# A change to a kernel

A Trainium2 kernel in raw Bass. Each change is traced through the code before it is run; then its result is given, and at the end why.

## The inputs

From the reference program:

~~~python
D_MODEL = 1024
BATCH = 1
SEQ = 256
DEPTH = 1
DEC_BATCH = 8
DEC_SEQ = 4
PAST_LEN = 2048
PAGE_SIZE = 128
POOL_WINDOWS = (2, 4, 8, 16)
POOL_GROUPS = len(POOL_WINDOWS)
POOL_GROUP_DIM = 128
POOL_DIM = POOL_GROUPS * POOL_GROUP_DIM
POOL_BUF = max(POOL_WINDOWS) - 1
N_HEADS = 8
HEAD_DK = 128
HEAD_DV = 128
QK_DIM = N_HEADS * HEAD_DK
V_DIM = N_HEADS * HEAD_DV
CONV_WIDTH = 4
CONV_DIM = 2 * QK_DIM + V_DIM
DELTA_CHUNK = 64
N_GROUPS = 4
EXPERTS_PER_GROUP = 8
N_EXPERTS = N_GROUPS * EXPERTS_PER_GROUP
TOP_K = 2
D_EXPERT = 256
IN_DIM = POOL_DIM + CONV_DIM + 2 * N_HEADS + V_DIM + 2 * D_MODEL
SPLITS = [int(s) for s in np.cumsum([POOL_DIM, CONV_DIM, N_HEADS, N_HEADS, V_DIM, D_MODEL])]
EPS = 1e-6
kernel_name = 'hybrid_pool_gdn_hmoe_step'
_drawn_inputs = setup_inputs
def setup_inputs(seed: int = 0) -> dict:
    key = jax.random.key(seed)
    ks = jax.random.split(key, 28)
    f32 = jnp.float32
    L = DEPTH
    def nrm(k, shape, scale):
        return jax.random.normal(k, shape, f32) * scale
    dt = jax.random.uniform(ks[11], (L, N_HEADS), f32, 0.001, 0.1)
    return {
        'x_prompt': nrm(ks[0], (BATCH, SEQ, D_MODEL), 1.0),
        'x_sample': nrm(ks[1], (DEC_BATCH, DEC_SEQ, D_MODEL), 1.0),
        'cache_pool': nrm(ks[2], (L, DEC_BATCH, POOL_BUF, POOL_DIM), 1.0),
        'cache_conv': nrm(ks[3], (L, DEC_BATCH, CONV_WIDTH - 1, CONV_DIM), 1.0),
        'state_delta': nrm(ks[4], (L, DEC_BATCH, N_HEADS, HEAD_DK, HEAD_DV), 0.3),
        'norm1_w': 1.0 + nrm(ks[5], (L, D_MODEL), 0.02),
        'w_in': nrm(ks[6], (L, D_MODEL, IN_DIM), D_MODEL ** -0.5),
        'w_pool': nrm(ks[7], (L, POOL_GROUPS, POOL_GROUP_DIM, POOL_GROUP_DIM), POOL_GROUP_DIM ** -0.5),
        'pool_scale': 1.0 + nrm(ks[8], (L, POOL_DIM), 0.1),
        'w_conv': nrm(ks[9], (L, CONV_WIDTH, CONV_DIM), CONV_WIDTH ** -0.5),
        'a_log': jnp.log(jax.random.uniform(ks[10], (L, N_HEADS), f32, 1.0, 16.0)),
        'dt_bias': jnp.log(jnp.expm1(dt)),
        'o_norm_w': 1.0 + nrm(ks[12], (L, HEAD_DV), 0.02),
        'w_branch_pool': nrm(ks[13], (L, POOL_DIM, D_MODEL), POOL_DIM ** -0.5),
        'w_branch_delta': nrm(ks[14], (L, V_DIM, D_MODEL), V_DIM ** -0.5),
        'w_out': nrm(ks[15], (L, D_MODEL, D_MODEL), D_MODEL ** -0.5),
        'norm2_w': 1.0 + nrm(ks[16], (L, D_MODEL), 0.02),
        'w_router_group': nrm(ks[17], (L, D_MODEL, N_GROUPS), D_MODEL ** -0.5),
        'b_router_group': nrm(ks[18], (L, N_GROUPS), 0.01),
        'w_router_expert': nrm(ks[19], (L, D_MODEL, N_GROUPS, EXPERTS_PER_GROUP), D_MODEL ** -0.5),
        'b_router_expert': nrm(ks[20], (L, N_GROUPS, EXPERTS_PER_GROUP), 0.01),
        'w_gate': nrm(ks[21], (L, N_EXPERTS, D_MODEL, D_EXPERT), D_MODEL ** -0.5),
        'w_up': nrm(ks[22], (L, N_EXPERTS, D_MODEL, D_EXPERT), D_MODEL ** -0.5),
        'w_down': nrm(ks[23], (L, N_EXPERTS, D_EXPERT, D_MODEL), D_EXPERT ** -0.5),
        'final_norm_w': 1.0 + nrm(ks[24], (D_MODEL,), 0.02),
    }
def setup_inputs(seed=0):
    import zlib
    import numpy as np
    out = dict(_drawn_inputs(seed))
    spreads = {}
    factors = {'b_router_expert': 5.374, 'final_norm_w': 2.856}
    for name, (base, spread) in spreads.items():
        noise = np.random.default_rng([zlib.crc32(name.encode()), seed]).standard_normal(out[name].shape)
        drawn = base * np.exp(spread * noise) if base else spread * noise
        out[name] = __import__('jax').numpy.asarray(drawn.astype(out[name].dtype))
    for name, factor in factors.items():
        out[name] = (out[name] * factor).astype(out[name].dtype)
    return out
~~~

## The kernel

This version passes the check below. Parts that the changes do not touch are left out, as marked.

~~~python
from contextlib import ExitStack
import concourse.bass as bass
from concourse import mybir
F32 = mybir.dt.float32
I32 = mybir.dt.int32
U32 = mybir.dt.uint32
ALU = mybir.AluOpType
ACT = mybir.ActivationFunctionType
AX = mybir.AxisListType
P = 128
D = 1024
KD = D // P
TP = 256
BD, TD = 8, 4
TS = BD * TD
# ... lines 16 to 19 left out
DK = 128
NG = 4
PBUF = 15
CW = 4
NQKV = 3 * H
POOL_C, QKV_C = 0, NG * P
AB_C = QKV_C + NQKV * P
Z_C = AB_C + 2 * H
GATE_C = Z_C + H * P
NE, NGR, EPG = 32, 4, 8
FE = 256
QE = 4
CAP = P // QE
ROUNDS = -(-T // CAP)
QUADS = NE // QE
MORE_MAX = (ROUNDS - 1) * QUADS // 2
FAR = 1.0e6
NEVER = -1.0e30
LOW = -3.0e38
RW = 8 + NE
EPS = 1e-6
SLOT = 8 * 256
RA = 6
PROJ = ([QKV_C + P * c for c in range(NQKV)] + [POOL_C + P * g for g in range(NG)]
        + [Z_C + P * h for h in range(H)] + [GATE_C + P * m for m in range(2 * KD)])
N_V, N_POOL, N_Z, N_GATE, N_PROJ = 2 * H, NQKV, NQKV + NG, NQKV + NG + H, len(PROJ)
IN_ITEMS = N_PROJ // 2
BP_ITEMS, BD_ITEMS, WO_ITEMS = 2, 4, 4
A_ITEMS = IN_ITEMS + BP_ITEMS + BD_ITEMS + WO_ITEMS
ARENA = 50560
CE = CW - 1 + TP
EW = CE + BD * (CW - 1 + TD)
PE0 = PBUF + TP
EPW = PE0 + BD * (PBUF + TD)
NACC = EW - (CW - 1)
RAWC = CE - (CW - 1)
RAWN = EW - RAWC
LEAD_GATES = 9
Z_AHEAD = 2
LATE_GATES = range(N_GATE + LEAD_GATES, N_PROJ)
TILE, HALF = 32, P // 2
BESIDE = 2
N_MERGE, N_YEV = 10, 5
GROUPS = [(c, hg) for c in range(2) for hg in range(2)]
# ... lines 64 to 70 stand in the diff
N_SLOTS = 16
WO_STEPS = [(2, None)] + [(t, j) for t in range(2) for j in range(WO_ITEMS)]
LAST_STEP = len(WO_STEPS) - 1
ORDER = (2, 0, 1)
LOGIT_BANK, RANK_BANK = {2: 6, 0: 7, 1: 6}, {2: 6, 0: 7, 1: 7}
ROW_BANK = (5, 6, 7, 2)
PIECES = [(0, 0), (1, 0), (0, 1), (1, 1), (2, None)]
NY = len(PIECES)
PEEL = 2
FIRST_TURNS, TURN = 1 + NT + 2, 1 + 2 + 1 + NT
def hybrid_step(nc, x_prompt, x_sample, cache_pool, cache_conv, state_delta, norm1_w, w_in, w_pool,
                pool_scale, w_conv, a_log, dt_bias, o_norm_w, w_branch_pool, w_branch_delta, w_out,
                norm2_w, w_router_group, b_router_group, w_router_expert, b_router_expert, w_gate,
                w_up, w_down, final_norm_w, y_prompt, y_sample, new_pool_prompt, new_conv_prompt,
                new_delta_prompt, new_pool_sample, new_conv_sample, new_delta_sample):
    x_rows = [x_prompt[0, 0:P, :], x_prompt[0, P:TP, :], x_sample.rearrange("b t d -> (b t) d")]
    y_rows = [y_prompt[0, 0:P, :], y_prompt[0, P:TP, :], y_sample.rearrange("b t d -> (b t) d")]
    def dram(name, shape, dt=F32):
        return nc.dram_tensor(name, shape, dt, kind="Internal").ap()
    def image(name):
        flat = dram(name, (8 * (16 * 2 * H * P + 16),))
        blocks = flat.rearrange("(m r) -> m r", m=8)[:, 0:16 * 2 * H * P]
        return (flat[0:P * 2 * H * P].rearrange("(p n) -> p n", p=P),
                blocks.rearrange("m (j g i) -> m j g i", j=16, g=2 * H)[:, :, :, 0:16])
    a_image, a_blocks = image("a_image")
    x_image = dram("x_image", (P, 2 * H * TILE))
    with ExitStack() as ctx:
        def sb(name, shape, dt=F32):
            return ctx.enter_context(nc.sbuf_tensor(name, shape, dt))
        def sem(name):
            return ctx.enter_context(nc.semaphore(name))
        ps = [ctx.enter_context(nc.psum_tensor(f"ps{i}", [P, 512], F32)) for i in range(8)]
        arena = sb("arena", [P, ARENA])
        class Cut:
            def __init__(self, at):
                self.at = at
            def take(self, n, parts=P):
                self.at += n
                assert self.at <= ARENA, self.at
                return arena[0:parts, self.at - n:self.at]
        slots = [arena[:, SLOT * i:SLOT * (i + 1)] for i in range(2 * RA)]
        low = Cut(RA * SLOT)
        AT = low.take(2 * H * P).rearrange("p (g i) -> p g i", i=P)
        X = low.take(2 * H * P)
        XT = low.take(2 * H * P).rearrange("p (g i) -> p g i", i=P)
# ... lines 116 to 163 left out
        lower = high.take(TILE)
# ... lines 165 to 180 left out
        kq, vnq = quads(wk.take(2 * P)), quads(wk.take(2 * P))
        vx = rb_room4.rearrange("p (b e) -> p b e", b=BD)
# ... lines 183 to 186 left out
        def by_tile(v, n):
            return v.rearrange("p (g c) -> p g c", c=n)
        Xc, Yt = by_tile(X[:, 0:2 * H * TILE], TILE), by_tile(X[:, 6 * H * TILE:8 * H * TILE], TILE)
        half = by_tile(X[:, 2 * H * TILE:6 * H * TILE], HALF)
        X64, Y64 = half[0:HALF], half[HALF:P]
        XTc = by_tile(arena[:, work0 + 256:work0 + 256 + 2 * H * TILE], TILE)
# ... lines 193 to 272 left out
        state = [v if i < 2 else (v.rearrange("p r h i -> p (r h i)") if i == 2 else v).rearrange("p (b v) -> p b v", b=BD)
                 for i, v in enumerate(homes)]
# ... lines 275 to 295 left out
        S = Sems()
# ... lines 297 to 313 left out
        def _(sp):
# ... lines 315 to 317 left out
            def diagonal_blocks():
# ... lines 319 to 325 left out
                for m in range(8):
                    to = x_image[16 * m:16 * m + 16, :].rearrange("i (g c) -> g i c", c=TILE)
# ... lines 328 to 331 left out
                sp.dma_start(X[:, 0:2 * H * TILE], x_image).then_inc(S["diag"], 16)
            for i in range(A_ITEMS):
# ... lines 334 to 349 left out
                if i == RA + 15:
                    sp.wait_ge(S["memsets"], 1)
                    sp.dma_start(x_image, X[:, 0:2 * H * TILE]).then_inc(S["diag"], 16)
# ... lines 353 to 359 left out
            def gates(q, first, u):
                sp.wait_ge(S["m_gate"], q - 1)
                for e, s in enumerate(ODD_GATES if u else EVEN_GATES):
                    part_load(q, w_gate, first + e, s)
            def ups_downs(q, first):
                sp.wait_ge(S["m_up"], q)
                for e, s in enumerate(UPS):
                    part_load(q, w_up, first + e, s)
                sp.wait_ge(S["m_dn1"], q)
                for e, s in enumerate(DOWNS):
# ... lines 370 to 372 left out
            for e, s in enumerate(EVEN_GATES):
                part_load(0, w_gate, e, s)
            sp.wait_ge(S["bd_dve"], KD)
            for e, s in enumerate(UPS):
                part_load(0, w_up, e, s)
            for e, s in enumerate(DOWNS):
# ... lines 379 to 384 left out
            for e, s in enumerate(ODD_GATES):
# ... lines 386 to 408 left out
        def _(pool):
# ... lines 410 to 435 left out
            link(nc.gpsimd.memset(lower[:, TILE // 2:TILE], 0.0))
            for q in range(7, 0, -1):
                v = lower[:, 0:TILE // 2]
                link(nc.gpsimd.affine_select(out=v, in_=v, compare_op=ALU.is_ge, fill=float(q % 2 == 0), base=-16 * q,
                                             pattern=[[0, TILE // 2]], channel_multiplier=1))
# ... lines 441 to 494 left out
            def row_masks():
                for i, v in enumerate((g_, brk, rqk[:, :, 0:H])):
# ... lines 497 to 500 left out
            def own_columns(j):
                for g in range(SET):
                    for i, c in enumerate((SET * j + g, H + SET * j + g)):
# ... lines 504 to 509 left out
            for h in range(H):
                if h >= 1:
                    pool.wait_ge(S["rows"], h)
                for j, (mask, v) in enumerate(((triU, g_[:, 0:2, h]), (ident, brk[:, 0:2, h]))):
# ... lines 514 to 521 left out
                if h == 2:
                    nc.gpsimd.memset(XT, 0.0).then_inc(S["memsets"], 1)
# ... lines 524 to 526 left out
            nc.gpsimd.memset(X[:, 2 * H * TILE:6 * H * TILE], 0.0).then_inc(S["memsets"], 1)
            pool.wait_ge(S["sub_done"], 1)
            for h in range(H):
                nc.gpsimd.tensor_tensor(state[h], state[h], eGd[:, h, :].unsqueeze(2).to_broadcast([P, BD, P]),
                                        ALU.mult).then_inc(S["sd_mul"], 1)
# ... lines 532 to 544 left out
            for n, (t, j) in enumerate(WO_STEPS):
# ... lines 546 to 560 left out
            for k in range(4):
                v = cf[:, :, k:k + 1] if k < 2 else w12[:, :, k - 2:k - 1]
                for t, m in enumerate(TILES):
# ... lines 564 to 567 left out
        def _(act):
# ... lines 569 to 581 left out
            def load_states(j):
                for h in range(SET * j, SET * j + SET):
                    act.dma_start(state[h], state_delta[0, :, h].rearrange("b k v -> k b v")).then_inc(S[f"s_in{j}"], 16)
# ... lines 585 to 714 left out
                if h == 1:
                    act.wait_ge(S["stage_out"], 16 * 2 * (1 + BD))
                    load_states(1)
            evac(N_Z + Z_AHEAD + H)
            for n in range(N_GATE + 3, N_GATE + LEAD_GATES):
                evac(n)
            def flat(v):
                return v.rearrange("p g c -> p (g c)")
            def inner_copies():
                act.wait_ge(S["merge"], 1)
                act.wait_ge(S["memsets"], 4)
                for i in range(2):
                    own = slice(TILE * i, TILE * i + TILE)
                    nc.scalar.activation(X64[own, :, own], Xc[own], ACT.Copy).then_inc(S["xt_ev"], 1)
            def y_middle():
                act.wait_ge(S["y_pe"], 2)
                for i in (3, 1):
                    own = slice(TILE * i, TILE * i + TILE)
                    nc.scalar.activation(flat(Yt[own]), ps[2][own, :], ACT.Copy).then_inc(S["y_ev"], 1)
            def y_outer():
                act.wait_ge(S["y_pe"], 3)
                nc.scalar.activation(flat(Y64[:, 0:H]), ps[2][HALF:P, :], ACT.Copy).then_inc(S["y_ev"], 1)
            def outer_back():
                act.wait_ge(S["xx_pe"], 3)
                nc.scalar.activation(XT[0:HALF, 0:H, HALF:P], by_tile(ps[3][0:HALF, :], HALF), ACT.Copy,
                                     scale=-1.0).then_inc(S["merge"], 1)
            for i, chained in enumerate((None, inner_copies, y_middle, None, y_outer, outer_back, None)):
                if i != 1 and chained:
                    chained()
                evac(LATE_GATES[i])
                if i == 1:
                    chained()
            def scan_vn(n):
                act.wait_ge(S["vn_pe"], n + 1)
                nc.scalar.activation(vn4, ps[3][:, :], ACT.Copy).then_inc(S["vn_ev"], 1)
            def o_squares(n):
                c, hg = GROUPS[n]
                act.wait_ge(S["o_pe"], n + 1)
                for i in range(SET):
                    h = SET * hg + i
                    nc.scalar.activation(oTok[:, c, h * P:(h + 1) * P], ps[4][:, P * i:P * i + P], ACT.Square,
                                         scale=rqk[:, c, h:h + 1], accum_out=oss[:, c, h:h + 1]).then_inc(S["osq"], 1)
            def o_root(n, v):
                act.wait_ge(S["o_mean"], n + 1)
# ... lines 759 to 765 stand in the diff
            for j in range(2):
                nc.scalar.activation(tmpq[:, j], oq[:, j], ACT.Square, accum_out=oss[:, 2, j:j + 1]).then_inc(S["osq"], 1)
            for n, (c, hg) in enumerate(GROUPS):
                scan_vn(n)
                if n == 0:
                    o_root(0, orr[:, 2, 0:2])
                o_squares(n)
                o_root(n + 1, orr[:, c, SET * hg:SET * hg + SET])
                if n < 2:
                    store_states(range(SET * n, SET * n + SET))
            act.wait_ge(S["s_ev"], len(GROUPS))
            act.dma_start(new_delta_prompt[0, 0].rearrange("h k v -> k h v"), St).then_inc(S["out_dma"], 16)
            act.wait_ge(S["y_done"], N_Y)
            for n in range(2):
                act.dma_start(x2[:, n, :], x_rows[n]).then_inc(S["x_in"], 16)
            for j in range(4):
                act.dma_start(x2s[TS * j:TS * j + TS, :], x_rows[2][:, 256 * j:256 * j + 256]).then_inc(S["x_in"], 16)
            def norm_rows(full_to, packed_to, w, done):
                act.dma_start(full_to, w.partition_broadcast(P)).then_inc(S[done], 16)
                for j in range(4):
                    act.dma_start(packed_to[TS * j:TS * j + TS, :],
                                  w[256 * j:256 * j + 256].partition_broadcast(TS)).then_inc(S[done], 16)
            norm_rows(n2b, n2bs, norm2_w[0], "nb_in")
            def step_square(n):
                t, j = WO_STEPS[n]
                act.wait_ge(S["wo_dve"], n + 1)
                src = x2s if t == 2 else x2[:, t, 256 * j:256 * j + 256]
                nc.scalar.activation(xgT_room[:, 256 * (n % 8):256 * (n % 8) + 256], src, ACT.Square,
                                     accum_out=oss[:, t, 0 if t == 2 else j:(0 if t == 2 else j) + 1]).then_inc(S["wo_sq"], 1)
            def flip_evac(n):
                t, j = WO_STEPS[n]
                act.wait_ge(S["h2_t"], n + 1)
                if t == 2:
                    nc.scalar.activation(h2T[:, :, TP:T].rearrange("p (g c) t -> p c g t", c=2),
                                         ps[2][:, 0:256].rearrange("p (c g t) -> p c g t", c=2, g=4), ACT.Copy).then_inc(S["h2_ev"], 1)
                else:
                    nc.scalar.activation(h2T[:, 2 * j:2 * j + 2, P * t:P * t + P],
                                         ps[2 + n % 2][:, 0:256].rearrange("p (c t) -> p c t", c=2), ACT.Copy).then_inc(S["h2_ev"], 1)
            def root(t):
                act.wait_ge(S["z_dve"], 2 * ORDER.index(t) + 1)
                nc.scalar.activation(rs1[:, t:t + 1], rs1[:, t:t + 1], ACT.Sqrt).then_inc(S["z_root"], 1)
            def scale_rows(t):
                act.wait_ge(S["z_dve"], 2 * ORDER.index(t) + 2)
                act.wait_ge(S["xp_pool"], {2: 1, 0: 5, 1: 9}[t])
# ... lines 810 to 867 left out
            for j, (t, half) in enumerate(PIECES):
                act.wait_ge(S["m_yadd"], end * (2 * NY) + (j + 1 - NY))
                src = x2s if t == 2 else x2[:, t, 512 * half:512 * half + 512]
                n = src.shape[1]
                to = lead[:, t:t + 1] if half == 0 else tail_sq[:, t:t + 1]
# ... lines 873 to 880 left out
        def _(pe):
# ... lines 882 to 924 left out
            def squares_back():
                pe.wait_ge(S["ss_sc"], 1)
                for t, m in enumerate(TILES):
# ... lines 928 to 936 left out
            for n in range(NQKV + 1):
# ... lines 938 to 957 left out
                if n == 3:
                    pe.wait_ge(S["masks"], 2)
                    pe.wait_ge(S["ab_ev"], 1)
                    for t, m in enumerate(TILES):
# ... lines 962 to 1012 left out
            QUAD = [slice(TS * g, TS * g + TS) for g in range(SET)]
            def sample_rows():
                pe.wait_ge(S["decrb"], 3)
                pe.wait_ge(S["wp_ev"], NG)
                for g, own in enumerate(QUAD):
                    mm(ps[7][own, 0:6 * TS], ones[0:TS, 0:TS], rbd[:, g].rearrange("p r j i -> p (r j i)"), start=True, stop=True)
                for h in range(H):
                    j, g = divmod(h, SET)
                    at = 6 * TS + 2 * TS * j
                    last = mm(ps[7][QUAD[g], at:at + 2 * TS].rearrange("p (r t) -> p r t", r=2), qkvT[:, H + h, TP:T],
                              qkvT[:, h:h + H + 1:H, TP:T], start=True, stop=True)
                last.then_inc(S["dec_pe"], 1)
            def sample_tiles(n, at, w, left, right):
                pe.wait_ge(S["decdve"], n)
                for j in range(2):
                    for g, own in enumerate(QUAD):
                        last = mm(ps[7][own, at + w * j:at + w * j + w], left[own, j, :], right(own, j), start=True, stop=True)
                last.then_inc(S["dec_pe"], 1)
            def state_products(j):
                pe.wait_ge(S["newp_ev"], 2)
                pe.wait_ge(S["zb"], j + 1)
                pe.wait_ge(S[f"s_in{j}"], 16 * SET)
                for i in range(2):
                    for b_ in range(BD):
                        for g, own in enumerate(QUAD):
                            at = 2 * P * i + P * j
                            last = mm(ps[2][own, at:at + P], zb[:, g, i, TS * b_:TS * b_ + TS], state[SET * j + g][:, b_, :],
                                      start=(b_ == 0), stop=(b_ == BD - 1))
                last.then_inc(S["sd_pe"], 1)
            def sample_flips():
                pe.wait_ge(S["decdve"], 5)
                for i, c in enumerate((2 * H, H)):
                    for h in range(H):
                        j, g = divmod(h, SET)
                        at = 2 * P * i + P * j
                        last = mm(ps[7][QUAD[g], at:at + P], qkvT[:, c + h, TP:T], ident, start=True, stop=True)
                last.then_inc(S["dec_pe"], 1)
            pe.wait_ge(S["silu"], 3 * NQKV)
            for h in range(H):
                proj(N_Z + Z_AHEAD + h)
                prep(h)
                if h == 0:
                    sample_rows()
                if h == 2:
                    sample_tiles(2, 0, TS, Nq, lambda own, j: ident[own, own])
                if h == 3:
                    sample_tiles(3, 2 * TS, TS, tq, lambda own, j: Nq[own, j, :])
                if h == 4:
                    sample_tiles(4, 0, TS, IAq, lambda own, j: N2q[own, j, :])
                    state_products(0)
                if h == 5:
                    sample_flips()
            proj(N_Z + Z_AHEAD + H)
            state_products(1)
            for n in range(N_GATE + 3, N_GATE + LEAD_GATES):
                proj(n)
                if n == N_GATE + 3:
                    sample_tiles(7, 0, P, TTq, lambda own, j: Rq[own, j, :])
                if n == N_GATE + 4:
                    sample_tiles(8, 2 * P, P, aqq, lambda own, j: vnq[own, j, :])
            TILES_AT = [slice(TILE * i, TILE * i + TILE) for i in range(4)]
            def share(k):
# ... lines 1075 to 1089 stand in the diff
                if k == BESIDE:
                    pe.wait_ge(S["diag"], 16 * 19)
                    pe.wait_ge(S["prep_done"], H)
                for g in share(k):
                    for own in TILES_AT:
                        last = mm(ps[3][own, TILE * g:TILE * g + TILE], AT[own, g, own], Xc[own, g, :], start=True, stop=True)
                if k == KD - 1:
                    last.then_inc(S["y_pe"], 1)
            def inner_xx(k):
                if k == BESIDE:
                    pe.wait_ge(S["y_ev"], 1)
                    pe.wait_ge(S["xt_ev"], 1)
                for g in share(k):
                    for own in TILES_AT:
                        last = mm(ps[4][own, TILE * g:TILE * g + TILE], XTc[own, g, :], Yt[own, g, :], start=True, stop=True)
                if k == KD - 1:
                    last.then_inc(S["xx_pe"], 1)
# ... lines 1107 to 1112 stand in the diff
                                  Xc[TILES_AT[a], g, :], start=True, stop=True)
                if k == KD - 1:
                    last.then_inc(S["y_pe"], 1)
            def middle_xx(k):
# ... lines 1117 to 1133 stand in the diff
                              start=True, stop=True)
                if k == KD - 1:
                    last.then_inc(S["y_pe"], 1)
            def outer_xx(k):
                if k == BESIDE:
                    pe.wait_ge(S["merge"], 8)
                    pe.wait_ge(S["y_ev"], N_YEV)
                for g in share(k):
                    last = mm(ps[3 + g // H][0:HALF, HALF * (g % H):HALF * (g % H) + HALF], Y64[:, g, :], XT[HALF:P, g, HALF:P],
                              start=True, stop=True)
                if k == KD - 1:
# ... lines 1145 to 1152 stand in the diff
                pe.wait_ge(S["R_done"], n)
                for i, h in heads:
                    last = flip(ps[2][:, P * i:P * i + P], qkvT[:, 2 * H + h, P * c:P * c + P], P)
                last.then_inc(S["v_pe"], 1)
                pe.wait_ge(S["kd_done"], n)
                for i, h in heads:
                    last = flip(ps[5][:, P * i:P * i + P], qkvT[:, H + h, P * c:P * c + P], P)
                last.then_inc(S["k_pe"], 1)
                if c == 1:
                    pe.wait_ge(S["s_ev"], hg + 1)
                    for i, h in heads:
                        last = mm(ps[0][:, P * i:P * i + P], qkvT[:, H + h, P:TP], St[:, h, :], start=True, stop=True)
                    last.then_inc(S["ks_pe"], 1)
            def scan_b(n):
                c, hg = GROUPS[n]
                pe.wait_ge(S["R_done"], n + 1)
                pe.wait_ge(S["vn_ev"], n)
                if n == 0:
                    pe.wait_ge(S["merge"], N_MERGE)
                for i in range(SET):
                    last = mm(ps[3][:, P * i:P * i + P], XT[:, 2 * (SET * hg + i) + c, :], R4[:, P * i:P * i + P], start=True, stop=True)
                last.then_inc(S["vn_pe"], 1)
            def scan_c(n):
                c, hg = GROUPS[n]
                pe.wait_ge(S["vn_ev"], n + 1)
                pe.wait_ge(S["on"], n + 1 if n else 0)
                for i in range(SET):
                    h = SET * hg + i
                    o = ps[4][:, P * i:P * i + P]
                    if c == 1:
                        mm(o, qkvT[:, h, P:TP], St[:, h, :], start=True, stop=False)
                    last = mm(o, aqT[:, 2 * h + c, :], vn4[:, P * i:P * i + P], start=(c == 0), stop=True)
# ... lines 1185 to 1191 stand in the diff
                    last = mm(ps[6][:, P * i:P * i + P], kd4[:, P * i:P * i + P], vn4[:, P * i:P * i + P], start=True, stop=True)
                last.then_inc(S["s_pe"], 1)
            def sample_out():
                pe.wait_ge(S["on"], 1)
                for j in range(2):
                    last = flip(ps[7][:, P * j:P * j + P], oq[:, j], P)
                last.then_inc(S["ot_pe"], 1)
            def scan_out(n):
                c, hg = GROUPS[n]
                pe.wait_ge(S["on"], n + 2)
                pe.wait_ge(S["y_done"], n + 1)
                for i in range(SET):
                    h = SET * hg + i
                    last = flip(ps[7][:, P * i:P * i + P], oTok[:, c, h * P:(h + 1) * P], P)
                last.then_inc(S["ot_pe"], 1)
            def ring_wait(item):
                pe.wait_ge(ring_in[item % RA], 16 * (item // RA + 1))
            def branch_pool(d):
                item = IN_ITEMS + d // 4
                if d % 4 == 0:
                    ring_wait(item)
                if d >= 1:
                    pe.wait_ge(S["bp_dve"], d if d < 4 else d - 1)
                w = slots[item % RA].rearrange("p (k n) -> p k n", k=NG)
                for k in range(NG):
                    last = mm(ps[BP_BANK[d]][:, 0:T], w[:, k, P * (d % 4):P * (d % 4) + P], ypT[:, k, :],
# ... lines 1218 to 1223 stand in the diff
            scan_c(0)
            scan_a(1)
            scan_b(1)
            branch_pool(1)
            scan_c(1)
            scan_a(2)
            branch_pool(2)
            scan_b(2)
            sample_out()
            scan_c(2)
            scan_a(3)
            branch_pool(3)
            scan_b(3)
            scan_out(0)
            scan_c(3)
            scan_out(1)
            branch_pool(4)
            scan_out(2)
            branch_pool(5)
            branch_pool(6)
            scan_out(3)
            branch_pool(7)
            pe.wait_ge(S["y_done"], N_Y)
            for d in range(KD):
                item = IN_ITEMS + BP_ITEMS + d // 2
                if d % 2 == 0:
                    ring_wait(item)
                if d >= 2:
                    pe.wait_ge(S["bd_dve"], d - 1)
                w = slots[item % RA].rearrange("p (k n) -> p k n", k=KD)
                for k in range(KD):
                    last = mm(ps[2 + d % 2][:, 0:T], w[:, k, P * (d % 2):P * (d % 2) + P], zT[:, k, :],
                              start=(k == 0), stop=(k == KD - 1))
                last.then_inc(S["bd_pe"], 1)
            pe.wait_ge(S["bd_dve"], KD)
            pe.wait_ge(S["cols"], 1)
            pe.wait_ge(S["bd_dve"], KD + 1)
            def wo_half(n, ks):
                t, j = WO_STEPS[n]
                bank = ps[4 + n % 2]
                for k in ks:
                    if t == 2:
                        for q in range(WO_ITEMS):
                            w = slots[(A_ITEMS - WO_ITEMS + q) % RA].rearrange("p (k n) -> p k n", k=KD)
# ... lines 1268 to 1391 left out
            def spot_rows():
                for k in range(4):
                    pe.wait_ge(S["spots"], k + 1)
                    for t, m in enumerate(TILES):
# ... lines 1396 to 1398 left out
            def quad_products(i, u, final=False):
# ... lines 1400 to 1424 left out
                for half in range(2):
                    for c in range(2):
                        for e in range(QE):
                            w = slots[DOWNS[e]].rearrange("p (c n) -> p c n", c=2)
                            last = mm(ps[5 + half][CAP * e:CAP * e + CAP, :], actT[u][:, c, CAP * e:CAP * e + CAP],
                                      w[:, c, 512 * half:512 * half + 512], start=(c == 0), stop=(c == 1))
                    last.then_inc(S[f"m_dn{half}"], 1)
                pe.wait_ge(S["m_back"], q + 1)
                pe.wait_ge(S["m_dnA"], q + 1)
                for j, (t, half) in enumerate(PIECES):
# ... lines 1435 to 1442 left out
                    else:
                        last = mm(bank[:, :], back[:, P * t:P * t + P], dn[:, 512 * half:512 * half + 512],
# ... lines 1445 to 1459 left out
        def _(dve):
# ... lines 1461 to 1517 left out
            for n in range(NQKV):
# ... lines 1519 to 1522 left out
                if n == 3:
                    dve.wait_ge(S["pe_ab"], 2)
                    for t, m in enumerate(TILES):
# ... lines 1526 to 1552 left out
                if n == 5:
                    dve.wait_ge(S["pe_G"], 1)
                    dve.wait_ge(S["g_done"], 1)
                    for t, m in enumerate(TILES):
# ... lines 1557 to 1563 left out
                if n == N_V + 3:
                    dve.wait_ge(S["ssd"], 5)
                    for t, m in enumerate(TILES):
# ... lines 1567 to 1574 left out
                if n == N_V + 5:
# ... lines 1576 to 1584 left out
                    for i, v in enumerate((Gc, rk, rq, beta, nber, kds)):
# ... lines 1586 to 1613 left out
            def prep(h):
# ... lines 1615 to 1619 left out
                for c in range(2):
                    dve.wait_ge(S["expd"], 3 * h + c + 2)
                    for j, to in enumerate((aqT, AT)):
                        ins = V.scalar_tensor_tensor(to[:, 2 * h + c, :], products[:, TP * c + P * j:TP * c + P * j + P],
                                                     rqk[:, c, H + h:H + h + 1], Dt[:, P * c:P * c + P], ALU.mult, ALU.mult)
                link(ins)
                v = AT[:, 2 * h:2 * h + 2, :]
                link(V.tensor_tensor(v, v, rows[:, TP:2 * TP].rearrange("p (c t) -> p c t", c=2), ALU.mult))
                V.tensor_tensor(qkvT[:, h, P:TP], qkvT[:, h, P:TP], egq, ALU.mult).then_inc(S["prep_done"], 1)
            def over_sets(v):
                return v.unsqueeze(1).to_broadcast([P, 2, v.shape[1]])
            s_rows = ps[7][:, 0:6 * TS].rearrange("p (r j t) -> p r j t", r=3, j=2)
            s_qk = ps[7][:, 6 * TS:10 * TS].rearrange("p (j r t) -> p j r t", j=2, r=2)
            def sample_decay():
                dve.wait_ge(S["dec_pe"], 1)
                link(V.tensor_tensor(Dq, s_rows[:, 0], spread(Gc4, P, TS), ALU.subtract))
                V.tensor_scalar(Dq, Dq, 0.0, None, ALU.min).then_inc(S["decdve"], 1)
            def sample_masked():
                dve.wait_ge(S["dec_act"], 1)
                link(V.tensor_tensor(Dq, Dq, over_sets(causal4), ALU.mult))
                link(V.tensor_tensor(Dq, Dq, spread(rk4, P, TS), ALU.mult))
                link(V.tensor_tensor(aqq, s_qk[:, :, 0, :], Dq, ALU.mult))
                link(V.tensor_tensor(aqq, aqq, s_rows[:, 2], ALU.mult))
                link(V.tensor_tensor(Nq, s_qk[:, :, 1, :], Dq, ALU.mult))
                link(V.tensor_tensor(Nq, Nq, s_rows[:, 1], ALU.mult))
                V.tensor_tensor(Nq, Nq, over_sets(strict4), ALU.mult).then_inc(S["decdve"], 1)
            def sample_inverse(step):
                dve.wait_ge(S["dec_pe"], step + 2)
                here = quads(ps[7][:, 2 * TS * (step % 2):2 * TS * (step % 2) + 2 * TS])
                if step == 0:
                    link(V.tensor_copy(tq, here))
                    V.tensor_tensor(IAq, over_sets(eye4), tq, ALU.subtract).then_inc(S["decdve"], 1)
                if step == 1:
                    V.tensor_copy(N2q, here).then_inc(S["decdve"], 1)
                if step == 2:
                    link(V.tensor_tensor(Nq, over_sets(eye4), Nq, ALU.subtract))
                    V.tensor_tensor(TTq, Nq, here, ALU.add).then_inc(S["decdve"], 1)
            def sample_keys():
                dve.wait_ge(S["dec_pe"], 5)
                link(V.tensor_tensor(Rq, quads(ps[7][:, 0:2 * P]), spread(beta4, P, P), ALU.mult))
                V.tensor_tensor(kq, quads(ps[7][:, 2 * P:4 * P]), spread(kds4, P, P), ALU.mult).then_inc(S["decdve"], 1)
            def sample_values():
                dve.wait_ge(S["sd_pe"], 2)
                link(V.tensor_tensor(tmpq, quads(ps[2][:, 2 * P:4 * P]), spread(nber4, P, P), ALU.mult))
                link(V.tensor_tensor(oq, quads(ps[2][:, 0:2 * P]), spread(qs4, P, P), ALU.mult))
                V.tensor_tensor(Rq, Rq, tmpq, ALU.add).then_inc(S["decdve"], 1)
                dve.wait_ge(S["dec_pe"], 6)
# ... lines 1667 to 1685 stand in the diff
            for h in range(H):
                prep(h)
                if h == 0:
                    sample_decay()
                if h == 1:
                    sample_masked()
                if 2 <= h <= 4:
                    sample_inverse(h - 2)
                if h == 5:
                    sample_keys()
            sample_values()
            spread_v(0)
            dve.wait_ge(S["diag"], 16 * 10)
            dve.wait_ge(S["memsets"], 1 + 1)
            link(V.tensor_scalar(And, And, -1.0, None, ALU.mult))
            xd = Xd.rearrange("p (i c) -> p i c", i=16)
            an = And.rearrange("p (j i) -> p j i", i=16)
            for i in range(1, 16):
                pr = prod[:, 0:i * i].rearrange("p (c j) -> p c j", j=i)
                link(V.tensor_tensor(pr, xd[:, 0:i, 0:i].rearrange("p j c -> p c j"),
                                     an[:, 0:i, i].unsqueeze(1).to_broadcast([P, i, i]), ALU.mult))
                ins = V.tensor_reduce(xd[:, i, 0:i], pr, AX.X, ALU.add)
                if i < 15:
                    link(ins)
            ins.then_inc(S["sub_done"], 1)
            sample_output()
            def tiles_flipped():
                dve.wait_ge(S["diag"], 16 * 19)
                V.transpose(XTc.rearrange("p g c -> p (g c)"), X[:, 0:2 * H * TILE]).then_inc(S["xt_ev"], 1)
            def inner_merge():
                dve.wait_ge(S["y_pe"], 1)
                V.tensor_tensor(Yt, by_tile(ps[3][:, :], TILE), lower.unsqueeze(1).to_broadcast([P, 2 * H, TILE]),
                                ALU.mult).then_inc(S["y_ev"], 1)
# ... lines 1719 to 1724 stand in the diff
                    own = slice(TILE * i, TILE * i + TILE)
                    V.transpose(XT[own, :, own], Xc[own]).then_inc(S["merge"], 1)
            def negated(to, src):
                V.tensor_scalar(to, src, -1.0, None, ALU.mult).then_inc(S["merge"], 1)
            def middle_merge():
                dve.wait_ge(S["xx_pe"], 2)
# ... lines 1731 to 1753 stand in the diff
                c, hg = GROUPS[n]
                own = slice(SET * hg, SET * hg + SET)
                dve.wait_ge(S["v_pe"], n + 1)
                dve.wait_ge(S["vn_pe"], n)
                ins = V.tensor_tensor(by_head(R4), by_head(ps[2][:, :]), spread(beta[:, c, own], P, P), ALU.mult)
                if c == 1:
                    link(ins)
                    dve.wait_ge(S["ks_pe"], hg + 1)
                    for i in range(SET):
                        at = slice(P * i, P * i + P)
                        ins = V.scalar_tensor_tensor(R4[:, at], ps[0][:, at], nber[:, c, SET * hg + i:SET * hg + i + 1], R4[:, at],
                                                     ALU.mult, ALU.add)
                ins.then_inc(S["R_done"], 1)
            def scan_kd(n):
                c, hg = GROUPS[n]
                own = slice(SET * hg, SET * hg + SET)
                dve.wait_ge(S["k_pe"], n + 1)
                dve.wait_ge(S["s_pe"], n)
                V.tensor_tensor(by_head(kd4), by_head(ps[5][:, :]), spread(kds[:, c, own], P, P), ALU.mult).then_inc(S["kd_done"], 1)
            def scan_s(n):
                c, hg = GROUPS[n]
                dve.wait_ge(S["s_pe"], n + 1)
                if c == 0:
                    ins = V.tensor_copy(St[:, SET * hg:SET * hg + SET, :], by_head(ps[6][:, :]))
                else:
                    for i in range(SET):
                        h = SET * hg + i
                        ins = V.scalar_tensor_tensor(St[:, h, :], St[:, h, :], eGl[:, 1, h:h + 1], ps[6][:, P * i:P * i + P],
                                                     ALU.mult, ALU.add)
                ins.then_inc(S["s_ev"], 1)
            def o_mean(n, squares, to, src):
                dve.wait_ge(S["osq"], squares)
                V.tensor_scalar(to, src, 1.0 / P, EPS, ALU.mult, ALU.add).then_inc(S["o_mean"], 1)
            def scan_mean(n):
                c, hg = GROUPS[n]
                own = slice(SET * hg, SET * hg + SET)
                o_mean(n + 1, 2 + SET * (n + 1), orr[:, c, own], oss[:, c, own])
            def scan_norm(n):
                c, hg = GROUPS[n]
                own = slice(SET * hg, SET * hg + SET)
                dve.wait_ge(S["o_root"], n + 2)
                link(V.reciprocal(orr[:, c, own], orr[:, c, own]))
                link(V.tensor_tensor(orr[:, c, own], orr[:, c, own], rqk[:, c, own], ALU.mult))
                v = by_head(oTok[:, c, 4 * P * hg:4 * P * hg + 4 * P])
# ... lines 1798 to 1813 left out
            dve.wait_ge(S["merge"], N_MERGE)
            dve.wait_ge(S["proj_free"], free[N_PROJ - 1])
            dve.wait_ge(S["sdn_pe"], len(UNITS))
# ... lines 1817 to 1967 left out
            def quad_acts(i, u, final=False):
# ... lines 1969 to 1985 left out
                for j, (t, half) in enumerate(PIECES):
                    bank = ps[4 if (NY * u + j) % 2 else 7]
                    dve.wait_ge(S["m_y"], q * NY + (j + 1))
                    v = x2s if t == 2 else x2[:, t, 512 * half:512 * half + 512]
# ... lines 1990 to 2034 left out
def kernel(**inputs):
# ... lines 2036 to 2045 left out
    for i, shape in enumerate(_OUTS):
# ... lines 2047 to 2050 left out
~~~

## The check

Each version is built for the chip and then run in the instruction-level simulator with its race detector on. The run must end, and the outputs must be finite and agree with the reference within bounds. A version can fail by a data race, a semaphore race, a deadlock, NaN or inf, wrong values, a read of memory that it has not written, or a refusal by the build. The simulator fills memory that was never written with NaN and refuses most reads of bytes that still belong to an earlier tile.

## Change 1, to the kernel above

~~~diff
--- before.py
+++ after.py
@@ -64,7 +64,9 @@
 N_Y = len(GROUPS) + 1
 BP_BANK = [1 if d < 4 else d % 2 for d in range(KD)]
 SET = 4
-UNITS = [(j, p, half) for j in range(2) for p in range(2) for half in range(2)]
+UNITS = [(j, half) for j in range(2) for half in range(2)]
+UNIT_BANKS = ((6, 7, 2, 5), (6, 7, 5, 3), (6, 7, 5, 4), (6, 7, 2, 5))
+UNIT_AT = {0: 0, 1: 1, 2: 2, 5: 3}
 DIAG_AT = (N_GATE + 2) // 2 + RA - 1
 EVEN_GATES, ODD_GATES = (8, 9, 11, 12), (2, 3, 4, 5)
 UPS, DOWNS = (13, 14, 15, 6), (7, 10, 0, 1)
@@ -759,7 +761,7 @@
                 nc.scalar.activation(v, v, ACT.Sqrt).then_inc(S["o_root"], 1)
             def store_states(heads):
                 for h in heads:
-                    act.wait_ge(S["sdn_dve"], 4 * (h // 2) + 4)
+                    act.wait_ge(S["sdn_dve"], 8 * (h // SET) + 8)
                     act.dma_start(new_delta_sample[0, :, h].rearrange("b k v -> k b v"), state[h]).then_inc(S["sd_out"], 16)
             nc.scalar.activation(t4[:, 0, 0:1], t4[:, 0, 0:1], ACT.Sqrt)
             act.wait_ge(S["decdve"], 9)
@@ -1075,15 +1077,14 @@
                 at = [2 * H * (k + i - BESIDE) // (KD - BESIDE) for i in range(2)]
                 return range(at[0], at[1])
             def state_unit(u):
-                j, p, half = UNITS[u]
+                j, half = UNITS[u]
                 pe.wait_ge(S["vx_done"], j + 1)
                 if u == 0:
                     pe.wait_ge(S["decdve"], 9)
                 else:
-                    pe.wait_ge(S["sdn_dve"], 2 * u)
-                for i in range(2):
-                    own = QUAD[2 * p + i]
-                    last = mm(ps[6 + i][:, :], kq[own, j, :], vx[own, 4 * half:4 * half + 4, :].rearrange("p b e -> p (b e)"),
+                    pe.wait_ge(S["sdn_dve"], SET * u)
+                for g, own in enumerate(QUAD):
+                    last = mm(ps[UNIT_BANKS[u][g]][:, :], kq[own, j, :], vx[own, 4 * half:4 * half + 4, :].rearrange("p b e -> p (b e)"),
                               start=True, stop=True)
                 last.then_inc(S["sdn_pe"], 1)
             def inner_y(k):
@@ -1107,6 +1108,7 @@
             def middle_y(k):
                 if k == BESIDE:
                     pe.wait_ge(S["merge"], 1)
+                    pe.wait_ge(S["sdn_dve"], SET)
                 for g in share(k):
                     for a, b_ in ((0, 1), (2, 3)):
                         last = mm(ps[2][TILES_AT[b_], TILE * g:TILE * g + TILE], AT[TILES_AT[a], g, TILES_AT[b_]],
@@ -1117,17 +1119,19 @@
                 if k == BESIDE:
                     pe.wait_ge(S["y_ev"], 3)
                     pe.wait_ge(S["merge"], 5)
+                    pe.wait_ge(S["sdn_dve"], 2 * SET)
                 for g in share(k):
                     for a, b_ in ((0, 1), (2, 3)):
                         own = TILES_AT[b_]
-                        mm(ps[4][TILES_AT[a], TILE * g:TILE * g + TILE], Yt[own, g, :], XT[own, g, own], start=True, stop=True)
+                        mm(ps[2][TILES_AT[a], TILE * g:TILE * g + TILE], Yt[own, g, :], XT[own, g, own], start=True, stop=True)
                     own = TILES_AT[1]
                     last = mm(ps[3][own, TILE * g:TILE * g + TILE], XT[own, g, own], Yt[own, g, :], start=True, stop=True)
                 if k == KD - 1:
                     last.then_inc(S["xx_pe"], 1)
             def outer_y(k):
                 if k == BESIDE:
-                    pe.wait_ge(S["merge"], 6)
+                    pe.wait_ge(S["merge"], 8)
+                    pe.wait_ge(S["sdn_dve"], 3 * SET)
                     pe.wait_ge(S["xt_ev"], 3)
                 for g in share(k):
                     last = mm(ps[(2, 5)[g // H]][HALF:P, HALF * (g % H):HALF * (g % H) + HALF], AT[0:HALF, g, HALF:P], X64[:, g, :],
@@ -1145,8 +1149,8 @@
                     last.then_inc(S["xx_pe"], 1)
             for i, chained in enumerate((inner_y, inner_xx, middle_y, middle_xx, outer_y, outer_xx, None)):
                 proj(LATE_GATES[i], chained)
-                state_unit(i)
-            state_unit(len(UNITS) - 1)
+                if i in UNIT_AT:
+                    state_unit(UNIT_AT[i])
             def scan_a(n):
                 c, hg = GROUPS[n]
                 heads = list(enumerate(range(SET * hg, SET * hg + SET)))
@@ -1185,7 +1189,7 @@
                 last.then_inc(S["o_pe"], 1)
                 pe.wait_ge(S["kd_done"], n + 1)
                 if n == 0:
-                    pe.wait_ge(S["sdn_dve"], 2 * len(UNITS))
+                    pe.wait_ge(S["sdn_dve"], SET * len(UNITS))
                 else:
                     pe.wait_ge(S["s_ev"], n)
                 for i in range(SET):
@@ -1218,6 +1222,7 @@
                               start=(k == 0), stop=(k == NG - 1))
                 last.then_inc(S["bp_pe"], 1)
             pe.wait_ge(S["proj_free"], free[N_PROJ - 1])
+            pe.wait_ge(S["sdn_dve"], SET * len(UNITS))
             scan_a(0)
             scan_b(0)
             branch_pool(0)
@@ -1667,19 +1672,19 @@
                 last_as(V.tensor_copy(vnq, quads(ps[7][:, 0:2 * P])), "decdve", 8)
             def spread_v(j):
                 if j >= 1:
-                    dve.wait_ge(S["sdn_pe"], 4 * j)
+                    dve.wait_ge(S["sdn_pe"], 2 * j)
                 V.tensor_tensor(vx, vnq[:, j, :].unsqueeze(1).to_broadcast([P, BD, P]), spread(bmask4, P, P),
                                 ALU.mult).then_inc(S["vx_done"], 1)
             def sample_output():
                 dve.wait_ge(S["dec_pe"], 7)
                 V.tensor_tensor(oq, oq, quads(ps[7][:, 2 * P:4 * P]), ALU.add).then_inc(S["decdve"], 1)
             def state_adds(u):
-                j, p, half = UNITS[u]
-                dve.wait_ge(S["sd_mul"], SET * j + 2 * p + 2)
+                j, half = UNITS[u]
                 dve.wait_ge(S["sdn_pe"], u + 1)
-                for i in range(2):
-                    v = state[SET * j + 2 * p + i][:, 4 * half:4 * half + 4, :].rearrange("p b e -> p (b e)")
-                    V.tensor_tensor(v, v, ps[6 + i][:, :], ALU.add).then_inc(S["sdn_dve"], 1)
+                for g in range(SET):
+                    dve.wait_ge(S["sd_mul"], SET * j + g + 1)
+                    v = state[SET * j + g][:, 4 * half:4 * half + 4, :].rearrange("p b e -> p (b e)")
+                    V.tensor_tensor(v, v, ps[UNIT_BANKS[u][g]][:, :], ALU.add).then_inc(S["sdn_dve"], 1)
             dve.wait_ge(S["silu"], 3 * NQKV)
             dve.wait_ge(S["small_ev"], 4)
             dve.wait_ge(S["wp_pe"], NG)
@@ -1719,6 +1724,8 @@
                 state_adds(0)
                 dve.wait_ge(S["xx_pe"], 1)
                 V.tensor_tensor(Xc, Xc, by_tile(ps[4][:, :], TILE), ALU.subtract).then_inc(S["merge"], 1)
+                spread_v(1)
+                state_adds(1)
                 dve.wait_ge(S["memsets"], 4)
                 dve.wait_ge(S["merge"], 1)
                 for i in (3, 1, 2, 0):
@@ -1731,23 +1738,18 @@
                 negated(X64[TILE:HALF, :, 0:TILE], by_tile(ps[3][TILE:HALF, :], TILE))
                 for i in (2, 0):
                     own = slice(TILE * i, TILE * i + TILE)
-                    negated(XT[own, :, TILE * i + TILE:TILE * i + 2 * TILE], by_tile(ps[4][own, :], TILE))
+                    negated(XT[own, :, TILE * i + TILE:TILE * i + 2 * TILE], by_tile(ps[2][own, :], TILE))
             def outer_merge():
                 dve.wait_ge(S["y_pe"], 3)
                 V.tensor_copy(Y64[:, H:2 * H].rearrange("p g c -> p (g c)"), ps[5][HALF:P, :]).then_inc(S["y_ev"], 1)
-                state_adds(4)
                 dve.wait_ge(S["xx_pe"], 3)
                 negated(XT[0:HALF, H:2 * H, HALF:P], by_tile(ps[4][0:HALF, :], HALF))
             tiles_flipped()
             inner_merge()
-            state_adds(1)
             state_adds(2)
             middle_merge()
+            outer_merge()
             state_adds(3)
-            spread_v(1)
-            outer_merge()
-            for u in range(5, len(UNITS)):
-                state_adds(u)
             def by_head(v):
                 return v.rearrange("p (h e) -> p h e", h=SET)
             def scan_r(n):
~~~

### Trace

1. The hunks in order.
 - Constants: `UNITS` becomes four (j, half) pairs; `UNIT_BANKS` and `UNIT_AT` are new.
 - ACT `store_states`: `sdn_dve` threshold 8 or 16.
 - PE `state_unit`: four matmuls per unit into banks from `UNIT_BANKS`, waiting on `SET * u`.
 - `middle_y`: adds `sdn_dve` ≥ 4.
 - `middle_xx`: adds `sdn_dve` ≥ 8; XT part goes from ps[4] to ps[2].
 - `outer_y`: `merge` 6→8, adds `sdn_dve` ≥ 12.
 - PE loop: units after turns 0, 1, 2, 5.
 - `scan_c(0)`: `SET * len(UNITS)`; the same wait is added ahead of `scan_a(0)`.
 - DVE: `spread_v` waits on `2 * j`, `state_adds` does four adds, `inner_merge` gains `spread_v(1)` and `state_adds(1)`, `middle_merge` reads ps[2], and the tail is reordered.

2. Counts. Units are u0=(0,0), u1=(0,1), u2=(1,0), u3=(1,1). Each gives one `sdn_pe` and four `sdn_dve`, so the totals are 4 and 16. The later `dve.wait_ge(S["sdn_pe"], len(UNITS))` asks for 4, and `scan_c` asks for 16. Heads 0 to 3 finish both halves at `sdn_dve` 8, heads 4 to 7 at 16; `8 * (h // SET) + 8` gives exactly these. Any use of `sdn_pe` in left-out lines cannot be judged.

3. Who owned unit 0's banks 6, 7, 2, 5? The unit waits for `decdve` 9. The increments run decay 1, masked 2, inverses 3 to 5, keys 6, `Rq` 7, `vnq` 8, `sample_output` 9. The ps[2] readers in `sample_values` and the ps[7] readers are all behind that. For bank 5 the old first late user was `outer_y`, so this access moves much earlier. The prep banks are in left-out lines, but `inner_y`, earlier on PE, waits for `prep_done` H. `prep` waits for `expd` up to 3h+3, so those ACT exponentials are behind it too. No printed reader of bank 5 remains between the preps and unit 0.

4. Unit 1 uses 6, 7, 5, 3. Bank 3 was filled by `inner_y` and read by the `Yt` product, which gives `y_ev` 1; `inner_xx`, ahead of the unit on PE, waits for that. Could another increment supply that `y_ev` 1? ACT's `y_middle` needs `y_pe` 2, which is `middle_y`, later on PE. Banks 6, 7, 5 from unit 0 are read by `sdn_dve` 4, which the unit waits for.

5. Unit 2 uses 6, 7, 5, 4. Bank 4's `inner_xx` result is read by the `Xc` subtract, `merge` 1, and `middle_y` waits for it before this unit. Unit 1's banks are read by `sdn_dve` 8. For `vx`, `spread_v(1)` waits for `sdn_pe` 2, after both j=0 units have read it; unit 2 waits for `vx_done` 2. Neither an overwrite under a reader nor an early read remains.

6. ps[2] through the merge.
 - `middle_y` writes partitions 32:64 and 96:128; `sdn_dve` 4 means unit 0's bank 2 has been read.
 - ACT reads them, giving `y_ev` 2 and 3.
 - `middle_xx` waits for `y_ev` 3 before writing 0:32 and 64:96 of ps[2], so no ACT read overlaps in that bank.
 - Its ps[3] rows 32:64 need unit 1's bank 3 read: `sdn_dve` 8.
 - DVE reads `ps[2][own]` for i = 2, 0. Shape [32, 512] by tile is 16 by 32, the same as the written slots.

7. `outer_y` writes ps[2][64:128], overlapping the 64:96 rows just mentioned. Does `merge` 8 mean they were read? The subtract gives 1, four transposes give 5, X64 gives 6, the two negated XT pieces give 7 and 8. ACT's `outer_back` increment needs `xx_pe` 3, which is later on PE, so it cannot stand in. Its ps[5] rows need unit 2's read: `sdn_dve` 12. The bound suffices.

8. `outer_xx` writes ps[3] and ps[4], rows 0:64. Bank 3's last reader is the X64 piece, `merge` 6. Bank 4's is `state_adds(2)`, covered by the 12 awaited in `outer_y`. Unit 3 then takes 6, 7, 2, 5. ps[2][64:128] is read by ACT and ps[5][64:128] by DVE, both inside `N_YEV` = 5, awaited by `outer_xx`. The ps[2][0:32] piece is inside `merge` 8.

9. After the loop, `scan_a(0)` writes ps[2] and ps[5], which unit 3 now occupies. The added wait for 16 precedes it. `scan_b` writes ps[3] behind `merge` 10, which includes ACT's and DVE's outer reads; `scan_c` writes ps[4] after that on PE. Bank 6 is free at 16.

10. Deadlock, with DVE order against PE order.
 - DVE: `Yt`, adds 0 (`sdn_pe` 1, PE after turn 0), subtract (`xx_pe` 1, turn 1), spread 1 and adds 1 (`sdn_pe` 2, after turn 1), transposes.
 - Unit 1 needs only `sdn_dve` 4, already given before DVE waits for `sdn_pe` 2.
 - Adds 2 need unit 2, after turn 2; its `middle_y` needs `merge` 1 and 4, unit 2 needs 8 and `vx_done` 2, all earlier on DVE.
 - `middle_merge` needs turn 3, whose `merge` 5 and `sdn_dve` 8 precede it.
 - `outer_merge` needs `y_pe` 3 (turn 4: `merge` 8, 12, both done), then `xx_pe` 3 (turn 5: `y_ev` 5, its own copy and ACT's).
 - Adds 3 need unit 3, after turn 5. PE's wait for 16 stands after turn 6.

 ACT meets `inner_copies` after evac 1, `y_middle` before evac 2, `y_outer` before evac 4 and `outer_back` before evac 5, each fed by matmuls issued within that turn. No cycle appears.

11. Pool feeds `sd_mul` 1 to 8 in head order after `sub_done`, which DVE gave before `inner_merge`. `SET * j + g + 1` asks 1 to 4 and 5 to 8. The `memsets` increments stand ahead of the products on Pool, so moving adds 1 ahead of `memsets` 4 blocks nothing.

12. Row tiles. In one unit the four matmuls use four row tiles (32 partitions each, 128 columns) and go to four distinct banks. The Trainium skill's PSUM page reports the measured collision for different row tiles in one bank and quadrant; here banks differ. `middle_xx` puts row tiles 1 and 3 into ps[2] at quadrants 0 and 2. That page also quotes the vendor's stricter warning that different row tiles may not access one bank at the same time, but its measured collision concerns the same quadrant. The former ps[4] pair had this geometry too. Each unit write is 512 fp32, one bank, `start=True, stop=True`, and no group stays open there.

13. Values. Each unit multiplies `kq[own, j]` by half of `vx`, and `state_adds` puts bank g in `state[SET * j + g]` with the same half. All 16 (head, half) pairs occur once. The `vx` product reads `vnq[:, j]`, unaltered since `decdve` 8.

14. Everything printed closes. The riskiest new access is unit 0's early write of bank 5, closed by `prep_done` H as far as printed, followed by `outer_y` over ps[2][64:96], closed by `merge` ≥ 8. Residual doubt lies in left-out readers of bank 5 and left-out `sdn_pe` waits. The forecast is a pass.

Verdict before the run: it passes the check (chance of passing: 84 in 100).

### Result

The version passed the check.

## Why change 1 passed

A near version failed with a data race:

~~~text
PsumBankConflict: PSUM bank conflict (core 0): PE WRITE(ps2) and the earlier DVE READ(ps2) both use PSUM bank 2, partitions 0-31, and nothing orders them: the earlier instruction is DVE instruction #350 and engine PE is only synchronized with DVE instructions through #346.
Prior Instruction I-5284 : DVE TensorTensor wait:S[sd_mul]>=7 out=[dt.float32@arena_set+45231:[[50560, 128], [1, 512]]] in=[dt.float32@arena_set+45231:[[50560, 128], [1, 512]], dt.float32@ps2_set:[[512, 128], [1, 512]]] op=AluOpType.add  update:S[sdn_dve]++1
[cut]
~~~

From that version to this one:

~~~diff
--- before.py
+++ after.py
@@ -1223,4 +1223,5 @@
                 last.then_inc(S["bp_pe"], 1)
             pe.wait_ge(S["proj_free"], free[N_PROJ - 1])
+            pe.wait_ge(S["sdn_dve"], SET * len(UNITS))
             scan_a(0)
             scan_b(0)
~~~

The weakest place is the handover of ps[2] from unit 3 to `scan_a(0)`. `UNIT_BANKS` gives the last unit banks (6, 7, 2, 5). Its DVE reads, `state_adds(3)`, are the last adds on DVE, after `outer_merge()`. `scan_a(0)` then flips into ps[2] and ps[5]. Its own waits, `R_done` and `kd_done`, are at 0, and `proj_free` does not count these adds. The added `pe.wait_ge(S["sdn_dve"], SET * len(UNITS))` asks for 16, the last of 4 × 4 adds.

The near version differs by that line alone. Its message names the pair: a DVE add with `wait:S[sd_mul]>=7` and a PE write of ps2. 7 is `SET * j + g + 1` with j=1, g=2. Of units 2 and 3, only unit 3 has bank 2 at g=2. PE knew DVE through #346, likely the `Y64` copy awaited as `y_ev` 5 in `outer_xx`; the add is #350. The wait for 16 in `scan_c(0)` comes after the write.

In the kernel before the change the units used only ps[6] and ps[7], so that later wait was enough. The rule is the message's: accesses by two engines to one bank and overlapping partitions must be ordered. The Trainium skill's PSUM page agrees, by bank × quadrant. The pass settles nothing about the chip (not run).

The trace in hindsight. The forecast was right. Step 9 decided it: unit 3 still occupies ps[2] and ps[5], and the wait for 16 precedes `scan_a(0)`. Step 14 names other accesses as the riskiest, though the near version broke at the one in step 9.

Step 10 is false in "Unit 1 needs only `sdn_dve` 4": it also waits for `vx_done` 1, given by `spread_v(0)`, so no cycle follows.

Step 11 rests partly on left-out lines: "The `memsets` increments stand ahead of the products", while 4 are awaited and two are printed. Steps 2, 3 and 14 left open unseen `sdn_pe` waits and bank 5 readers; the pass settles these for the simulator only.

To carry over. When work units are regrouped onto more PSUM banks, find for each newly used bank the next writer after the last unit, and check that its wait covers the last unit's final read rather than relying on a wait placed further on for the old banks.
